# A change to a kernel

A Trainium2 kernel in Tile for eight cores. Each change is traced through the code before it is run; then its result is given, and at the end why.

## The inputs

From the reference program:

~~~python
D_MODEL = 1024
BATCH = 1
SEQ = 1024
DEPTH = 1
CONV_CH = D_MODEL
CONV_K = 31
HEAD_DIM = 128
N_HEADS = D_MODEL // HEAD_DIM
DELTA_W = N_HEADS * HEAD_DIM
SHORT_CONV = 5
N_DIR = 2
CHUNK = 64
D_FF = -(-8 * D_MODEL // (3 * 256)) * 256
PLE_DIM = 256
NORM_EPS = 1e-6
LN_EPS = 1e-5
IN_SIZES = (CONV_CH, CONV_CH, DELTA_W, DELTA_W, DELTA_W, DELTA_W,
            N_DIR * N_HEADS, N_DIR * N_HEADS, D_MODEL, D_MODEL)
IN_TOTAL = sum(IN_SIZES)
kernel_name = "hybrid_conformer_gdn_parallel_block"
_drawn_inputs = setup_float32
def setup_float32(seed: int = 0) -> dict:
    key = jax.random.key(0)
    ks = jax.random.split(key, 32)
    f32 = jnp.float32
    def nrm(k, shape, fan_in):
        return jax.random.normal(k, shape, f32) * (fan_in ** -0.5)
    def gain(k, shape):
        return 1.0 + 0.05 * jax.random.normal(k, shape, f32)
    def small(k, shape):
        return 0.01 * jax.random.normal(k, shape, f32)
    a_log = jnp.log(jax.random.uniform(ks[10], (DEPTH, N_DIR, N_HEADS), f32, 1.0, 16.0))
    dt = jnp.exp(jax.random.uniform(ks[11], (DEPTH, N_DIR, N_HEADS), f32,
                                    float(np.log(1e-3)), float(np.log(1e-1))))
    dt_bias = dt + jnp.log(-jnp.expm1(-dt))
    return {
        "x": jax.random.normal(ks[0], (BATCH, SEQ, D_MODEL), f32),
        "p": jax.random.normal(ks[1], (DEPTH, BATCH, SEQ, PLE_DIM), f32),
        "g_mix": gain(ks[2], (DEPTH, D_MODEL)),
        "w_in": nrm(ks[3], (DEPTH, D_MODEL, IN_TOTAL), D_MODEL),
        "conv_dw_w": nrm(ks[4], (DEPTH, CONV_K, CONV_CH), CONV_K),
        "conv_dw_b": small(ks[5], (DEPTH, CONV_CH)),
        "conv_ln_g": gain(ks[6], (DEPTH, CONV_CH)),
        "conv_ln_b": small(ks[7], (DEPTH, CONV_CH)),
        "w_conv_out": nrm(ks[8], (DEPTH, CONV_CH, D_MODEL), CONV_CH),
        "qkv_conv_w": nrm(ks[9], (DEPTH, SHORT_CONV, 3 * DELTA_W), SHORT_CONV),
        "a_log": a_log,
        "dt_bias": dt_bias,
        "delta_norm_g": gain(ks[12], (DEPTH, HEAD_DIM)),
        "w_delta_out": nrm(ks[13], (DEPTH, DELTA_W, D_MODEL), DELTA_W),
        "w_o": nrm(ks[14], (DEPTH, D_MODEL, D_MODEL), D_MODEL),
        "g_ffn": gain(ks[15], (DEPTH, D_MODEL)),
        "w_gate_up": nrm(ks[16], (DEPTH, D_MODEL, 2 * D_FF), D_MODEL),
        "w_down": nrm(ks[17], (DEPTH, D_FF, D_MODEL), D_FF),
        "g_pl": gain(ks[18], (DEPTH, D_MODEL)),
        "w_pl_gate": nrm(ks[19], (DEPTH, D_MODEL, D_MODEL), D_MODEL),
        "w_pl_proj": nrm(ks[20], (DEPTH, PLE_DIM, D_MODEL), PLE_DIM),
        "g_pl_proj": gain(ks[21], (DEPTH, D_MODEL)),
        "g_final": gain(ks[22], (D_MODEL,)),
    }
def setup_float32(seed=0):
    import zlib
    import numpy as np
    out = dict(_drawn_inputs(seed))
    spreads = {}
    factors = {'conv_dw_b': 8.0,
     'conv_ln_g': 2.96,
     'conv_ln_b': 28.544,
     'delta_norm_g': 4.071,
     'g_pl': 25.42,
     'g_pl_proj': 9.307,
     'g_ffn': 2.696}
    for name, (base, spread) in spreads.items():
        noise = np.random.default_rng([zlib.crc32(name.encode()), seed]).standard_normal(out[name].shape)
        drawn = base * np.exp(spread * noise) if base else spread * noise
        out[name] = __import__('jax').numpy.asarray(drawn.astype(out[name].dtype))
    for name, factor in factors.items():
        out[name] = (out[name] * factor).astype(out[name].dtype)
    return out
def setup_inputs():
    return {k: jnp.asarray(v).astype(jnp.bfloat16) for k, v in setup_float32(0).items()}
~~~

## The kernel

This version passes the check below. Parts that the changes do not touch are left out, as marked.

~~~python
import random
from contextlib import ExitStack
from concourse import mybir, bass
from concourse.libnrt import PhysicalAddress, get_dma_mask_from_physical, logical_to_physical_core_id
from concourse.masks import make_identity
BF = mybir.dt.bfloat16
F32 = mybir.dt.float32
I32 = mybir.dt.int32
A = mybir.AluOpType
ACTF = mybir.ActivationFunctionType
R = ("core_a", "core_b", "hbm")
def input_shard_spec():
    return {
        "conv_dw_w": (None, None, R),
        "conv_dw_b": (None, R),
        "a_log": (None, None, R),
        "dt_bias": (None, None, R),
        "p": (None, None, R, None),
    }
KB = 1024
LIVES = {}
def _life(names, size, a, b):
    for n in names.split():
        LIVES[n] = (size, a, b)
# ... lines 25 to 117 left out
_life("vraw", 2 * KB, 1, 4)
_life("wsa wsb wz hT", 2 * KB, 0, 6)
LIVES["hT"] = (16 * KB, 0, 6)
_life("Xc", 8448, 4, 7)
_life("cpad", 2112, 4, 7)
_life("wsa wsb wz zs", 2 * KB, 0, 7)
_life("zs", 2 * KB, 4, 7)
LIVES["hT"] = (16 * KB, 0, 7)
_life("raw0 raw1 tb", 2 * KB, 1, 6)
_life("tb", 2 * KB, 4, 6)
_life("sendc", 2 * KB, 4, 7)
_life("sendg", 4 * KB, 4, 8)
_life("gotc", 2 * KB, 5, 8)
_life("gotg", 4 * KB, 5, 8)
_life("osq oz dg", 2 * KB, 7, 7)
_life("ident4", KB, 0, 7)
_life("rr", 2 * KB, 7, 7)
del LIVES["rr"], LIVES["send1"], LIVES["got1"]
_life("ptok pT", 512, 10, 10)
_life("wpp", 4 * KB, 10, 10)
_life("gpp", 2 * KB, 10, 10)
_life("gfin", 2 * KB, 10, 12)
_life("plr scr3", 4 * KB, 10, 10)
_life("pl", 4 * KB, 10, 12)
_life("rB", 512, 9, 10)
del LIVES["raw2"], LIVES["raw3"], LIVES["raw4"]
WEND = [8] * 4 + [9] * 2 + [10] * 11 + [11] * 6 + [12] * 2
WSTART = []
BUDGET = 192 * KB
LIMIT = 184 * KB
def _starts():
    use = [sum(v[0] for v in LIVES.values() if v[1] <= p <= v[2]) for p in range(14)]
    lo = 2
    for i in range(25):
        while lo < WEND[i] and any(use[p] + 8 * KB > LIMIT for p in range(lo, WEND[i] + 1)):
            lo += 1
        WSTART.append(lo)
        for p in range(lo, WEND[i] + 1):
            use[p] += 8 * KB
        LIVES[f"w{i}"] = (8 * KB, lo, WEND[i])
_starts()
def _place():
    rnd = random.Random(1)
    for attempt in range(400):
        key = {n: (v[0] * (1 + v[2] - v[1])) * (1.0 if attempt == 0 else rnd.uniform(0.3, 1.7)) for n, v in LIVES.items()}
        done, off, top = [], {}, 0
        for n in sorted(LIVES, key=lambda n: (-key[n], n)):
            sz, a, b = LIVES[n]
            sz = -(-sz // 64) * 64
            busy = sorted((o, o + s) for o, s, a2, b2 in done if not (b2 < a or b < a2))
            o = 0
            for lo, hi in busy:
# ... lines 170 to 178 left out
class ActSets:
    def __init__(self, tc):
        self.tc, self.nc = tc, tc.nc
        self.prev_load = None
        self.cur = []
    def _dep(self, later, earlier):
        self.tc.add_manual_dep(
            later.ins, earlier.ins.name,
            mybir.DependencyInfo(mybir.DependencyClass.NoSync, mybir.DependencyReason.DATA),
            reason="activation table order")
    def switch(self, name):
        ld = self.nc.scalar.preload_act_table_set(name)
        for i in self.cur:
            self._dep(ld, i)
        if self.prev_load is not None and not self.cur:
            self._dep(ld, self.prev_load)
        self.prev_load = ld
        self.cur = []
    def __call__(self, out, in_, func, **kw):
        i = self.nc.scalar.activation(out=out, in_=in_, func=func, **kw)
        if self.prev_load is not None:
            self._dep(i, self.prev_load)
        self.cur.append(i)
        return i
def kernel(tc, ins, outs):
    nc = tc.nc
    G8 = [list(range(8))]
    sp, act, dve, pool_e, pe = nc.sync, nc.scalar, nc.vector, nc.gpsimd, nc.tensor
    pid = nc.sync.partition_id()
    LNEXP, SILU = "natural_log_exp_and_others", "silu_and_others"
    st = ActSets(tc)
# ... lines 210 to 212 left out
    with es:
        const = es.enter_context(tc.sbuf_pool(name="const", bufs=1))
        ps = es.enter_context(tc.psum_pool(name="ps", bufs=6))
        big = es.enter_context(tc.sbuf_pool(name="big", bufs=1))
        offs = _place()
        def T(name, shape, dt, bufs=1):
            if name in offs:
                return big.tile(shape, dt, name=name, tag=name, bufs=bufs, offset=offs[name])
            return const.tile(shape, dt, name=name, tag=name, bufs=bufs)
        def bank(dt=F32, tag="g", shape=None):
            return ps.tile(shape or [128, 512], dt, tag=tag, bufs={"g": 5, "f": 2, "s": 1}[tag], name=tag)
        xs_in = [T(f"x{i}", [128, 1024], BF) for i in range(8)]
        gmixb = T("gmixb", [128, 1024], BF)
        prm_rows = T("prm_rows", [80, 128], BF)
        dtb = T("dtb", [128, 2], BF)
        alb = T("alb", [128, 2], BF)
        def seg(off, name):
            t = T(name, [128, 8, 128], BF)
            sp.dma_start(out=t[:], in_=wi[:, bass.ds(pid * 128 + off, 128)].rearrange("(k p) c -> p k c", p=128))
            return t
# ... lines 233 to 242 left out
        for s in range(3):
            sp.dma_start(out=prm_rows[32 + 5 * s:37 + 5 * s, :], in_=ins["qkv_conv_w"][0][:, bass.ds(pid * 128 + 1024 * s, 128)])
        sp.dma_start(out=prm_rows[31:32, :], in_=ins["conv_dw_b"][:, :])
        sp.dma_start(out=prm_rows[47:48, :], in_=ins["delta_norm_g"][:, :])
        for nm, r0 in (("conv_ln_g", 48), ("conv_ln_b", 56), ("g_ffn", 64), ("g_pl", 72)):
            sp.dma_start(out=prm_rows[r0:r0 + 8, :], in_=ins[nm][0].rearrange("(k c) -> k c", c=128))
        sp.dma_start(out=wab[:], in_=wi[:, 6144:6176].rearrange("(k p) c -> p k c", p=128))
        sp.dma_start(out=dtb[:], in_=ins["dt_bias"][0].rearrange("d o -> (d o)").partition_broadcast(128))
        sp.dma_start(out=alb[:], in_=ins["a_log"][0].rearrange("d o -> (d o)").partition_broadcast(128))
        sp.dma_start(out=tap_rows[0:7, :, :], in_=ins["conv_dw_w"][0][0:28, :].rearrange("(m j) c -> m j c", j=4))
        sp.dma_start(out=tap_rows[7:8, 0:3, :], in_=ins["conv_dw_w"][0][28:31, :].rearrange("(m j) c -> m j c", j=3))
        wv = seg(4096, "wv")
        wz = seg(5120, "wz")
        wgb = seg(1024, "wgb")
        wga = seg(0, "wga")
        wsa = seg(6176, "wsa")
        wsb = seg(7200, "wsb")
        H = [slice(0, 512), slice(512, 1024)]
        W = {}
        def behind(first, later):
            tc.add_manual_dep(later.ins, first.ins.name, mybir.DependencyInfo(mybir.DependencyClass.NoSync, mybir.DependencyReason.DATA), reason="issue order")
        def gate(i, dep):
            if dep is not None:
                tc.add_manual_dep(i.ins, dep.ins.name, mybir.DependencyInfo(mybir.DependencyClass.Sync, mybir.DependencyReason.DATA), reason="load behind an exchange")
        def stage(n, dep=None):
            for i in range(25):
                if WSTART[i] != n:
                    continue
                t = T(f"w{i}", [128, 4096], BF)
                if i < 6 or i >= 23:
                    name = ["w_conv_out", "w_delta_out", "w_o"][i // 2] if i < 6 else "w_pl_gate"
                    hf = i % 2 if i < 6 else i - 23
                    v = t[:].rearrange("p (k n) -> p k n", k=8)
                    gate(sp.dma_start(out=v, in_=ins[name][0][:, hf * 512:(hf + 1) * 512].rearrange("(k p) n -> p k n", p=128)), dep)
                elif i < 17:
                    c = i - 6
                    v = t[:].rearrange("p (k g n) -> p k g n", k=8, g=2)
                    for g in range(2):
                        gate(sp.dma_start(out=v[:, :, g, :], in_=ins["w_gate_up"][0][:, g * 2816 + c * 256: g * 2816 + (c + 1) * 256].rearrange("(k p) n -> p k n", p=128)), dep)
                else:
                    c = i - 17
                    m = 4 if c < 5 else 2
                    v = t[:].rearrange("p (k n) -> p k n", k=4)
                    gate(sp.dma_start(out=v[:, 0:m, :], in_=ins["w_down"][0][c * 512:c * 512 + m * 128, :].rearrange("(k p) n -> p k n", p=128)), dep)
                W[i] = v
        identb = const.tile([128, 128], BF, name="identb")
        make_identity(nc, identb[:])
        identf = const.tile([128, 128], F32, name="identf")
        pool_e.tensor_copy(out=identf[:], in_=identb[:])
        onesb = const.tile([128, 128], BF, name="onesb")
        dve.memset(onesb[:], 1.0)
        onesd = const.tile([128, 128], BF, name="onesd")
        dve.memset(onesd[:], 1.0 / 1024.0)
        onesf = const.tile([128, 128], F32, name="onesf")
        dve.memset(onesf[:], 1.0)
        cst = const.tile([128, 4], F32, name="cst")
        dve.memset(cst[:, 0:1], 1e-6)
        dve.memset(cst[:, 1:2], 1e-5)
        dve.memset(cst[:, 2:3], 1.0)
        dve.memset(cst[:, 3:4], -0.5)
        def rpow(out, in_):
            pool_e.tensor_scalar(out=out, in0=in_, scalar1=1e-6, scalar2=None, op0=A.add)
            pool_e.tensor_tensor(out=out, in0=out, in1=cst[:, 3:4], op=A.pow)
        ms = T("ms", [128, 8], F32)
        rinv = T("rinv", [128, 8], F32)
        hT = T("hT", [128, 8, 1024], BF)
        scr = T("scr", [128, 1024], BF)
        scr2 = T("scr2", [128, 1024], BF)
        st.switch(LNEXP)
        for i2 in range(0, 8, 2):
            for i in (i2, i2 + 1):
                if i % 2 == 0:
                    act.activation(out=scr[:], in_=xs_in[i][:], func=ACTF.Square, scale=1.0 / 32.0, accum_out=ms[:, i:i + 1])
                else:
                    dve.scalar_tensor_tensor(out=scr2[:], in0=xs_in[i][:], scalar=1.0 / 1024.0, in1=xs_in[i][:], op0=A.mult, op1=A.mult, accum_out=ms[:, i:i + 1])
            st(rinv[:, i2:i2 + 2], ms[:, i2:i2 + 2], ACTF.Ln, bias=cst[:, 0:1])
            st(rinv[:, i2:i2 + 2], rinv[:, i2:i2 + 2], ACTF.Exp, scale=-0.5)
            for i in (i2, i2 + 1):
                dve.tensor_scalar(out=xs_in[i][:], in0=xs_in[i][:], scalar1=rinv[:, i:i + 1], scalar2=None, op0=A.mult)
                dve.tensor_tensor(out=xs_in[i][:], in0=xs_in[i][:], in1=gmixb[:], op=A.mult)
                tp = bank(BF, "g", [128, 8, 128])
                for k in range(8):
                    pe.transpose(tp[:, k, :], xs_in[i][:, k * 128:(k + 1) * 128], identb[:])
                act.copy(out=hT[:, :, i * 128:(i + 1) * 128], in_=tp[:])
        pp = bank(BF, "s", [128, 112])
        pe.transpose(pp[:, 0:80], prm_rows[:], identb[0:80, 0:80])
        tap2 = T("tap2", [8, 4, 4, 32], BF)
        pool_e.tensor_copy(out=tap2[:], in_=tap_rows[:].rearrange("p j (c i) -> p c j i", c=4))
        for c in range(4):
            pe.transpose(pp[:, 80 + c * 8:88 + c * 8], tap2[:, c].rearrange("p j i -> p (j i)"), identb[0:8, 0:8])
        prm = const.tile([128, 80], F32, name="prm")
        dve.tensor_copy(out=prm[:], in_=pp[:, 0:80])
# ... lines 335 to 337 left out
        for t in range(15):
            dve.tensor_scalar(out=dsc[:, t, :], in0=identb[:], scalar1=prm[:, 32 + t:33 + t], scalar2=None, op0=A.mult)
        ij = T("ij", [128, 128], I32)
        pool_e.iota(ij[:], pattern=[[-1, 128]], base=0, channel_multiplier=1)
# ... lines 342 to 348 left out
        NEG = -30000.0
# ... lines 350 to 367 left out
        stage(1)
        def proj(w, hf, tag="g"):
            o = bank(tag=tag)
            for k in range(8):
                pe.matmul(o[:], w[:, k, :], hT[:, k, hf * 512:(hf + 1) * 512], start=(k == 0), stop=(k == 7))
            return o
# ... lines 374 to 377 left out
        U = T("U", [128, 4, 8], F32)
# ... lines 379 to 384 left out
        AU = T("AU", [128, 4, 8], F32)
# ... lines 386 to 394 left out
        GG = bank(F32, "s", [128, 4, 8])
# ... lines 396 to 398 left out
        GS = T("GS", [128, 4, 8], F32)
# ... lines 400 to 412 left out
        for hf in range(2):
# ... lines 414 to 427 left out
        for hf in range(2):
            act.copy(out=pads[2][:, 2 + hf * 512:514 + hf * 512], in_=proj(wv, hf, "f")[:])
        for hf in range(2):
# ... lines 431 to 436 left out
        raws = []
# ... lines 438 to 468 left out
        with tc.high_priority(offset=4000):
# ... lines 470 to 477 left out
            XP = T("XPt", [128, 5, 2, 8], F32)
# ... lines 479 to 489 left out
            EX = T("EX", [128, 5, 16], F32)
            st(EX[:].rearrange("p a b -> p (a b)"), XP[:].rearrange("p a b c -> p (a b c)"), ACTF.Exp)
            RC = T("RC", [128, 3, 2, 16], BF)
# ... lines 493 to 498 left out
            RCT = T("RCT", [96, 128], BF)
            rct_copy = dve.tensor_copy(out=RCT[:], in_=rtp[:])
        stage(3)
        with tc.high_priority(offset=4000):
# ... lines 503 to 506 left out
            KQ = T("KQ", [128, 16, 2, 128], BF)
            for g in range(4):
                pool_e.tensor_copy(out=Xg[g][:].rearrange("p a b c -> p (a b) c"), in_=identb[:].unsqueeze(1).broadcast_to([128, 8, 128]))
            for kind in (0, 1):
                for hf in range(2):
# ... lines 512 to 516 left out
                    for d in range(2):
# ... lines 518 to 523 left out
                        E = T("E", [128, 512], BF, bufs=2)
# ... lines 525 to 531 left out
        with tc.high_priority(offset=4000):
            st(vtok[:], vraw[:], ACTF.Silu)
        stage(4)
        with tc.high_priority(offset=4000):
            for l in range(7):
                b = 1 << l
                for g in range(4):
# ... lines 539 to 542 left out
                    P = Pb[g][l % 2]
# ... lines 544 to 553 left out
                for g in range(4):
# ... lines 555 to 558 left out
                    P = Pb[g][l % 2]
# ... lines 560 to 568 left out
                    if l < 6:
                        (dve.tensor_copy if g == 3 else act.copy)(out=x4[:, 0, :, f, :], in_=o4[:, 0])
                    (dve.tensor_copy if g == 1 else act.copy)(out=x4[:, 1, :, s_, :], in_=o4[:, 1])
        with tc.high_priority(offset=4000):
            VK = T("VK", [128, 16, 2, 128], BF)
            DQ = T("DQ", [128, 16, 128], BF)
            for j in range(16):
                c = j % 8
                behind(rct_copy, dve.tensor_scalar(out=VK[:, j, 0, :], in0=vtok[:, c, :], scalar1=EX[:, 4, j:j + 1], scalar2=None, op0=A.mult))
                behind(rct_copy, dve.tensor_scalar(out=VK[:, j, 1, :], in0=ktok[:, c, :], scalar1=EX[:, 0, j:j + 1], scalar2=-1.0, op0=A.mult, op1=A.mult))
                behind(e_exp[3], act.activation(out=KQ[:, j, 0, :], in_=ktok[:, c, :], func=ACTF.Copy, scale=EX[:, 2, j:j + 1]))
                pool_e.tensor_scalar(out=DQ[:, j, :], in0=identb[:], scalar1=EX[:, 1, j:j + 1], scalar2=None, op0=A.mult)
        zs = T("zs", [128, 1024], BF)
        cpad = T("cpad", [128, 1056], BF)
        pool_e.memset(cpad[:, 0:15], 0.0)
        pool_e.memset(cpad[:, 1039:1056], 0.0)
        sendc = T("sendc", [128, 8, 128], BF)
        sendg = T("sendg", [128, 8, 2, 128], BF)
        send2 = T("send2", [128, 8, 128], BF)
        tb = T("tb", [128, 1024], BF)
        st(tb[:], raws[0][:], ACTF.Tanh, scale=0.5)
        dve.scalar_tensor_tensor(out=cpad[:, 15:1039], in0=tb[:], scalar=1.0, in1=raws[1][:], op0=A.add, op1=A.mult)
        Xc = T("Xc", [128, 4, 1056], BF)
        for c in range(4):
            for j in range(4):
                sp.dma_start(out=Xc[32 * j:32 * j + 32, c, 0:1052], in_=cpad[32 * c:32 * c + 32, j:j + 1052])
        for hf in range(2):
            st(zs[:, H[hf]], proj(wz, hf, "f")[:], ACTF.Silu)
        dve.tensor_scalar(out=zs[:], in0=zs[:], scalar1=prm[:, 47:48], scalar2=None, op0=A.mult)
        for hf in range(2):
            o = bank(tag="f")
            for m in range(8):
                for c in range(4):
                    pe.matmul(o[32 * c:32 * c + 32, :], wcv[:, c * 8 + m, :], Xc[:, c, 4 * m + hf * 512:4 * m + hf * 512 + 512], start=(m == 0), stop=(m == 7), tile_position=(0, 32 * c))
            dve.tensor_scalar(out=sendc[:, hf * 4:hf * 4 + 4, :], in0=o[:].rearrange("p (a b) -> p a b", a=4), scalar1=prm[:, 31:32], scalar2=None, op0=A.add)
        stage(5)
        xown = T("xown", [128, 1024], BF)
        sp.dma_start(out=xown[:], in_=x[bass.ds(pid * 128, 128), :])
        gotc = T("gotc", [128, 8, 128], BF)
        with tc.collective(replica_groups=G8, shared_outs=[gotc[:]], sems=1) as cc:
            (r,) = cc.sems
            n = cc.remote_dma_broadcast_einops(gotc[:], sendc[:], remote_sem=r, rearrange="R P S F -> S P R F")
            cc.wait_inc(r, n, acquire=[gotc[:]])
        for g, w in ((0, wsa), (1, wsb)):
            for hf in range(2):
                st(sendg[:, hf * 4:hf * 4 + 4, g, :], proj(w, hf, "f")[:].rearrange("p (a b) -> p a b", a=4), ACTF.Tanh, scale=0.5)
        cv = gotc[:]
        mp = bank(F32, "f", [128, 128])
        for k in range(8):
            pe.matmul(mp[:], onesd[:], gotc[:, k, :], start=(k == 0), stop=(k == 7))
        xc = T("xc", [128, 8, 128], BF)
        dve.tensor_tensor(out=xc[:], in0=cv, in1=mp[:].unsqueeze(1).broadcast_to([128, 8, 128]), op=A.subtract)
        xsq = T("xsq", [128, 8, 128], BF)
        dve.tensor_tensor(out=xsq[:], in0=xc[:], in1=xc[:], op=A.mult)
        vp = bank(F32, "f", [128, 1])
        for k in range(8):
            pe.matmul(vp[:], xsq[:, k, :], onesd[:, 0:1], start=(k == 0), stop=(k == 7))
        vcol = T("vcol", [128, 2], F32)
        rsd = T("rsd", [128, 128], F32)
        dve.tensor_scalar(out=vcol[:, 0:1], in0=vp[:], scalar1=1e-5, scalar2=None, op0=A.add)
        pool_e.tensor_tensor(out=vcol[:, 1:2], in0=vcol[:, 0:1], in1=cst[:, 3:4], op=A.pow)
        dve.tensor_scalar(out=rsd[:], in0=identf[:], scalar1=vcol[:, 1:2], scalar2=None, op0=A.mult)
        rp = bank(F32, "f", [128, 128])
        pe.matmul(rp[:], onesf[:], rsd[:], start=True, stop=True)
        dve.tensor_tensor(out=xc[:], in0=xc[:], in1=rp[:].unsqueeze(1).broadcast_to([128, 8, 128]), op=A.mult)
        cn = T("cn", [128, 8, 128], BF)
        for k in range(8):
            st(cn[:, k, :], xc[:, k, :], ACTF.Silu, scale=prm[:, 48 + k:49 + k], bias=prm[:, 56 + k:57 + k])
        t1 = T("t1", [128, 8, 128], F32)
        yT = T("yT", [128, 8, 128], BF)
        first_mm = {}
        def chmajor(w, src, hf, tag="g"):
            o = bank(tag=tag)
            for n4 in range(4):
                for k in range(8):
                    mm = pe.matmul(o[:, n4 * 128:(n4 + 1) * 128], W[w[hf]][:, k, n4 * 128:(n4 + 1) * 128], src[:, k, :], start=(n4 == 0 and k == 0), stop=(k == 7), skip_group_check=True)
                    first_mm.setdefault(w[hf], mm)
            return o[:].rearrange("p (a b) -> p a b", a=4)
        for hf in range(2):
            act.copy(out=t1[:, hf * 4:hf * 4 + 4, :], in_=chmajor((0, 1), cn, hf, "f"))
        stage(6)
        with tc.high_priority(offset=4000):
            UW = T("UW", [128, 16, 2, 128], BF)
            AQ = T("AQ", [128, 16, 2, 128], BF)
            order = []
            for i in range(4):
                order += [(0, 2 * i), (1, 6 - 2 * i)]
            def make_aq(n, d, c):
                j = d * 8 + c
                o2 = bank()
                o2v = o2[:].rearrange("p (e a b) -> p e a b", e=2, a=2)
                for e in range(2):
                    pe.matmul(o2v[:, e, 1], qtok[:, c + e, :], DQ[:, j + e, :], start=(e == 0), stop=False, skip_group_check=True)
                for e in range(2):
                    pe.matmul(o2v[:, e], UW[:, j + e, 1, :], KQ[:, j + e], start=False, stop=True, skip_group_check=True)
                (dve.tensor_copy if n % 2 else act.copy)(out=AQ[:, j:j + 2], in_=o2v)
            for n, (d, c) in enumerate(order):
                j = d * 8 + c
                g, m = d * 2 + c // 4, c % 4
                o = bank()
                for e in range(2):
                    pe.matmul(o[:, e * 256:(e + 1) * 256], Xg[g][:, 1, m + e, :], VK[:, j + e].rearrange("p a b -> p (a b)"), start=(e == 0), stop=True, skip_group_check=True)
                ov = o[:].rearrange("p (e a b) -> p e a b", e=2, a=2)
                (act.copy if n % 2 else dve.tensor_copy)(out=UW[:, j:j + 2], in_=ov)
                if n >= 2:
                    make_aq(n - 2, *order[n - 2])
            for n in (6, 7):
                make_aq(n, *order[n])
        stage(7)
        with tc.high_priority(offset=4000):
            S = [T(f"S{d}", [128, 8, 128], BF) for d in range(2)]
            for step in range(7):
                for d in range(2):
                    c = step if d == 0 else 7 - step
                    cn = c + 1 if d == 0 else c - 1
                    j = d * 8 + c
                    o = bank(F32, "g", [128, 128])
                    pe.matmul(o[:], KQ[:, j, 0, :], UW[:, j, 0, :], start=True, stop=(step == 0))
                    if step:
                        pe.matmul(o[:], AQ[:, j, 0, :], S[d][:, c, :], start=False, stop=True)
                    if step:
                        dve.scalar_tensor_tensor(out=S[d][:, cn, :], in0=S[d][:, c, :], scalar=EX[:, 3, j:j + 1], in1=o[:], op0=A.mult, op1=A.add)
                    else:
                        act.copy(out=S[d][:, cn, :], in_=o[:])
        with tc.high_priority(offset=4000):
            for hf in range(2):
                o = bank()
                for c4 in range(4):
                    c = hf * 4 + c4
                    first = c4 == 0
                    oc = o[:, c4 * 128:(c4 + 1) * 128]
                    for d in range(2):
                        j = d * 8 + c
                        pe.matmul(oc, UW[:, j, 0, :], KQ[:, j, 1, :], start=first, stop=False, skip_group_check=True)
                        first = False
                        if not (c == 0 and d == 0) and not (c == 7 and d == 1):
                            pe.matmul(oc, S[d][:, c, :], AQ[:, j, 1, :], start=False, stop=True, skip_group_check=True)
                osq = T("osq", [128, 512], BF, bufs=2)
                act.activation(out=osq[:], in_=o[:], func=ACTF.Square)
                sso = bank(F32, "g", [128, 4])
                for c4 in range(4):
                    pe.matmul(sso[:, c4:c4 + 1], osq[:, c4 * 128:(c4 + 1) * 128], onesb[:, 0:1], start=(c4 == 0), stop=True, skip_group_check=True)
                orr = T("orr", [128, 2, 4], F32, bufs=2)
                dve.tensor_scalar(out=orr[:, 0, :], in0=sso[:], scalar1=1.0 / 128.0, scalar2=1e-6, op0=A.mult, op1=A.add)
                pool_e.tensor_tensor(out=orr[:, 1, :], in0=orr[:, 0, :], in1=cst[:, 3:4].broadcast_to([128, 4]), op=A.pow)
                oz = T("oz", [128, 512], F32)
                dve.tensor_tensor(out=oz[:], in0=o[:], in1=zs[:, hf * 512:(hf + 1) * 512], op=A.mult)
                dg = T("dg", [128, 4, 128], BF, bufs=2)
                dve.tensor_tensor(out=dg[:], in0=ident4[:], in1=orr[:, 1, :].unsqueeze(2).broadcast_to([128, 4, 128]), op=A.mult)
                rbo = bank()
                pe.matmul(rbo[:], onesb[:], dg[:].rearrange("p a b -> p (a b)"), start=True, stop=True)
                dve.tensor_tensor(out=send2[:, hf * 4:hf * 4 + 4, :], in0=oz[:].rearrange("p (a b) -> p a b", a=4), in1=rbo[:].rearrange("p (a b) -> p a b", a=4), op=A.mult)
        gotg = T("gotg", [128, 8, 2, 128], BF)
        with tc.collective(replica_groups=G8, shared_outs=[gotg[:]], sems=1) as cc:
            (r,) = cc.sems
            n = cc.remote_dma_broadcast_einops(gotg[:].rearrange("p r a b -> p r (a b)"), sendg[:].rearrange("p r a b -> p r (a b)"), remote_sem=r, rearrange="R P S F -> S P R F")
            cc.wait_inc(r, n, acquire=[gotg[:]])
        dve.scalar_tensor_tensor(out=t1[:], in0=gotg[:, :, 0, :], scalar=1.0, in1=t1[:], op0=A.add, op1=A.mult)
        got2 = T("got2", [128, 8, 128], BF)
        with tc.collective(replica_groups=G8, shared_outs=[got2[:]], sems=1) as cc:
            (r,) = cc.sems
            n = cc.remote_dma_broadcast_einops(got2[:], send2[:], remote_sem=r, rearrange="R P S F -> S P R F")
            cc.wait_inc(r, n, acquire=[got2[:]])
        for hf in range(2):
            o = chmajor((2, 3), got2, hf)
            if hf == 0:
                gate_mm = first_mm[2]
                stage(8, gate_mm)
            t2 = T("t2", [128, 4, 128], F32, bufs=2)
            dve.scalar_tensor_tensor(out=t2[:], in0=gotg[:, hf * 4:hf * 4 + 4, 1, :], scalar=1.0, in1=o, op0=A.add, op1=A.mult)
            dve.tensor_tensor(out=yT[:, hf * 4:hf * 4 + 4, :], in0=t1[:, hf * 4:hf * 4 + 4, :], in1=t2[:], op=A.add)
        stage(9)
        xr2 = T("xr2", [128, 1024], F32)
        nst = T("nst", [128, 3, 4], F32)
        def half_T(hf, gcol, dst, i):
            hb = T("hb", [128, 512], BF, bufs=2)
            act.copy(out=hb[:], in_=xr2[:, H[hf]])
            sq = T("sqs", [128, 512], F32, bufs=2)
            act.activation(out=sq[:], in_=xr2[:, H[hf]], func=ACTF.Square, scale=1.0 / 32.0, accum_out=nst[:, i, hf:hf + 1])
            tp = bank(BF, "g", [128, 4, 128])
            for k in range(4):
                pe.transpose(tp[:, k, :], hb[:, k * 128:(k + 1) * 128], identb[:])
            dve.tensor_tensor(out=dst[:, hf * 4:hf * 4 + 4, :], in0=tp[:], in1=prm[:, gcol + hf * 4:gcol + hf * 4 + 4].unsqueeze(2).broadcast_to([128, 4, 128]), op=A.mult)
        def rstd(i):
            pool_e.tensor_scalar(out=nst[:, i, 2:3], in0=nst[:, i, 0:1], scalar1=nst[:, i, 1:2], scalar2=1e-6, op0=A.add, op1=A.add)
            pool_e.tensor_tensor(out=nst[:, i, 3:4], in0=nst[:, i, 2:3], in1=cst[:, 3:4], op=A.pow)
            return nst[:, i, 3:4]
        h2 = T("h2", [128, 8, 128], BF)
        for hf in range(2):
            o = bank()
            for k in range(8):
                pe.matmul(o[:], yT[:, k, :], W[4 + hf][:, k, :], start=(k == 0), stop=(k == 7))
            dve.scalar_tensor_tensor(out=xr2[:, H[hf]], in0=o[:], scalar=0.5, in1=xown[:, H[hf]], op0=A.mult, op1=A.add)
            half_T(hf, 64, h2, 0)
        r0 = rstd(0)
        rdg = T("rdg", [128, 128], F32)
        dve.tensor_scalar(out=rdg[:], in0=identf[:], scalar1=r0, scalar2=None, op0=A.mult)
        rB = T("rB", [128, 128], F32)
        rb = bank(F32, "s", [128, 128])
        pe.matmul(rb[:], onesf[:], rdg[:], start=True, stop=True)
        act.copy(out=rB[:], in_=rb[:])
        stage(10)
        ptok = T("ptok", [128, 256], BF)
        sp.dma_start(out=ptok[:], in_=ins["p"][0][0])
        wpp = T("wpp", [128, 2, 1024], BF)
        sp.dma_start(out=wpp[:], in_=ins["w_pl_proj"][0].rearrange("(k p) n -> p k n", p=128))
        gpp = T("gpp", [128, 1024], BF)
        sp.dma_start(out=gpp[:], in_=ins["g_pl_proj"][0].partition_broadcast(128))
        gfin = T("gfin", [128, 1024], BF)
        sp.dma_start(out=gfin[:], in_=ins["g_final"][:].partition_broadcast(128))
        hh = T("hh", [128, 22, 128], BF)
        for c in range(11):
            o = bank()
            ov = o[:].rearrange("p (g a b) -> p g a b", g=2, a=2)
            first = True
            for g in range(2):
# ... lines 785 to 787 left out
                        first = False
            gu = T("gu", [128, 2, 2, 128], F32, bufs=3)
            dve.tensor_tensor(out=gu[:].rearrange("p g a b -> p (g a) b"), in0=o[:].rearrange("p (x b) -> p x b", b=128), in1=rB[:].unsqueeze(1).broadcast_to([128, 4, 128]), op=A.mult)
            sg = T("sg", [128, 2, 128], F32, bufs=3)
            st(sg[:], gu[:, 0], ACTF.Silu)
            dve.tensor_tensor(out=hh[:, 2 * c:2 * c + 2, :], in0=gu[:, 1], in1=sg[:], op=A.mult)
        tp = bank(BF, "f", [128, 2, 128])
        for k in range(2):
            pe.transpose(tp[:, k, :], ptok[:, k * 128:(k + 1) * 128], identb[:])
        pT = T("pT", [128, 2, 128], BF)
        act.copy(out=pT[:], in_=tp[:])
        plr = T("plr", [128, 1024], F32)
        pss = T("pss", [128, 2], F32)
        scr3 = T("scr3", [128, 1024], F32)
        for hf in range(2):
            o = bank(tag="f")
            for k in range(2):
                pe.matmul(o[:], pT[:, k, :], wpp[:, k, hf * 512:(hf + 1) * 512], start=(k == 0), stop=(k == 1))
            act.copy(out=plr[:, hf * 512:(hf + 1) * 512], in_=o[:])
        act.activation(out=scr3[:], in_=plr[:], func=ACTF.Square, scale=1.0 / 32.0, accum_out=pss[:, 0:1])
        rpow(pss[:, 1:2], pss[:, 0:1])
        pl = T("pl", [128, 1024], F32)
        dve.tensor_scalar(out=pss[:, 1:2], in0=pss[:, 1:2], scalar1=0.5, scalar2=None, op0=A.mult)
        dve.scalar_tensor_tensor(out=pl[:], in0=plr[:], scalar=pss[:, 1:2], in1=gpp[:], op0=A.mult, op1=A.mult)
        stage(11)
        h3 = T("h3", [128, 8, 128], BF)
        for hf in range(2):
            o = bank()
            for f in range(22):
                pe.matmul(o[:], hh[:, f, :], W[17 + f // 4][:, f % 4, H[hf]], start=(f == 0), stop=(f == 21))
            dve.tensor_tensor(out=xr2[:, H[hf]], in0=o[:], in1=xr2[:, H[hf]], op=A.add)
            half_T(hf, 72, h3, 1)
            dve.tensor_tensor(out=xr2[:, H[hf]], in0=xr2[:, H[hf]], in1=pl[:, H[hf]], op=A.add)
# ... lines 821 to 825 left out
        for hf in range(2):
# ... lines 827 to 841 left out
        NP = 4
# ... lines 843 to 862 left out
~~~

## The check

Each version is built for the chip and then run in the instruction-level simulator with its race detector on. The run must end, and the outputs must be finite and agree with the reference within bounds. A version can fail by a data race, a semaphore race, a deadlock, NaN or inf, wrong values, a read of memory that it has not written, or a refusal by the build. The simulator fills memory that was never written with NaN and refuses most reads of bytes that still belong to an earlier tile. Tile gives a tile its slot at its first write; tiles of one tag take their slots in the order in which the code first writes them, while other ready work may be reordered; a deadlock over slots is found when the kernel is built. The race detector takes semaphore waits and drains, with what follows from them, as order. Queue order serves between TensorE's matmuls and transposes, except in the row-tile case below; on another engine it does not order a compute instruction's write after an earlier compute instruction's read, whatever the distance. It also counts as data races, when nothing orders them, two engines on one PSUM bank and 32-partition quadrant, reads included; two matmuls from different row tiles of one tiling mode into one bank and quadrant; and two Pool instructions in which different Q7 cores both read or both write the same 16 partitions, the cores being counted from each operand's start partition. A wait on an engine's compute instruction covers its earlier compute instructions. Most reads of SBUF or PSUM bytes last written under another tensor's name are refused, padding included.

## Change 1, to the kernel above

~~~diff
--- before.py
+++ after.py
@@ -140,6 +140,14 @@
 _life("plr scr3", 4 * KB, 10, 10)
 _life("pl", 4 * KB, 10, 12)
 _life("rB", 512, 9, 10)
+_life("VK", 8 * KB, 4, 7)
+del LIVES["UW"], LIVES["tb"]
+_life("AQ", 8 * KB, 6, 7)
+_life("sendg gotg", 4 * KB, 8, 8)
+_life("xc xsq cn", 2 * KB, 6, 8)
+_life("t1", 4 * KB, 8, 8)
+_life("yT xown", 2 * KB, 8, 9)
+_life("rsd", 512, 6, 8)
 del LIVES["raw2"], LIVES["raw3"], LIVES["raw4"]
 WEND = [8] * 4 + [9] * 2 + [10] * 11 + [11] * 6 + [12] * 2
 WSTART = []
@@ -264,7 +272,17 @@
         def gate(i, dep):
             if dep is not None:
                 tc.add_manual_dep(i.ins, dep.ins.name, mybir.DependencyInfo(mybir.DependencyClass.Sync, mybir.DependencyReason.DATA), reason="load behind an exchange")
+        gates = {}
+        prev_w = []
+        def wload(out, in_, dep):
+            i = sp.dma_start(out=out, in_=in_)
+            if dep is not None:
+                gate(i, dep)
+            if prev_w:
+                behind(prev_w[-1], i)
+            prev_w.append(i)
         def stage(n, dep=None):
+            dep = gates.get("late") if n > 8 else dep
             for i in range(25):
                 if WSTART[i] != n:
                     continue
@@ -273,17 +291,17 @@
                     name = ["w_conv_out", "w_delta_out", "w_o"][i // 2] if i < 6 else "w_pl_gate"
                     hf = i % 2 if i < 6 else i - 23
                     v = t[:].rearrange("p (k n) -> p k n", k=8)
-                    gate(sp.dma_start(out=v, in_=ins[name][0][:, hf * 512:(hf + 1) * 512].rearrange("(k p) n -> p k n", p=128)), dep)
+                    wload(v, ins[name][0][:, hf * 512:(hf + 1) * 512].rearrange("(k p) n -> p k n", p=128), dep)
                 elif i < 17:
                     c = i - 6
                     v = t[:].rearrange("p (k g n) -> p k g n", k=8, g=2)
                     for g in range(2):
-                        gate(sp.dma_start(out=v[:, :, g, :], in_=ins["w_gate_up"][0][:, g * 2816 + c * 256: g * 2816 + (c + 1) * 256].rearrange("(k p) n -> p k n", p=128)), dep)
+                        wload(v[:, :, g, :], ins["w_gate_up"][0][:, g * 2816 + c * 256: g * 2816 + (c + 1) * 256].rearrange("(k p) n -> p k n", p=128), dep)
                 else:
                     c = i - 17
                     m = 4 if c < 5 else 2
                     v = t[:].rearrange("p (k n) -> p k n", k=4)
-                    gate(sp.dma_start(out=v[:, 0:m, :], in_=ins["w_down"][0][c * 512:c * 512 + m * 128, :].rearrange("(k p) n -> p k n", p=128)), dep)
+                    wload(v[:, 0:m, :], ins["w_down"][0][c * 512:c * 512 + m * 128, :].rearrange("(k p) n -> p k n", p=128), dep)
                 W[i] = v
         identb = const.tile([128, 128], BF, name="identb")
         make_identity(nc, identb[:])
@@ -309,21 +327,26 @@
         scr = T("scr", [128, 1024], BF)
         scr2 = T("scr2", [128, 1024], BF)
         st.switch(LNEXP)
-        for i2 in range(0, 8, 2):
-            for i in (i2, i2 + 1):
-                if i % 2 == 0:
-                    act.activation(out=scr[:], in_=xs_in[i][:], func=ACTF.Square, scale=1.0 / 32.0, accum_out=ms[:, i:i + 1])
-                else:
-                    dve.scalar_tensor_tensor(out=scr2[:], in0=xs_in[i][:], scalar=1.0 / 1024.0, in1=xs_in[i][:], op0=A.mult, op1=A.mult, accum_out=ms[:, i:i + 1])
-            st(rinv[:, i2:i2 + 2], ms[:, i2:i2 + 2], ACTF.Ln, bias=cst[:, 0:1])
-            st(rinv[:, i2:i2 + 2], rinv[:, i2:i2 + 2], ACTF.Exp, scale=-0.5)
-            for i in (i2, i2 + 1):
-                dve.tensor_scalar(out=xs_in[i][:], in0=xs_in[i][:], scalar1=rinv[:, i:i + 1], scalar2=None, op0=A.mult)
-                dve.tensor_tensor(out=xs_in[i][:], in0=xs_in[i][:], in1=gmixb[:], op=A.mult)
-                tp = bank(BF, "g", [128, 8, 128])
-                for k in range(8):
-                    pe.transpose(tp[:, k, :], xs_in[i][:, k * 128:(k + 1) * 128], identb[:])
-                act.copy(out=hT[:, :, i * 128:(i + 1) * 128], in_=tp[:])
+        def x_square(i):
+            if i % 2 == 0:
+                act.activation(out=scr[:], in_=xs_in[i][:], func=ACTF.Square, scale=1.0 / 32.0, accum_out=ms[:, i:i + 1])
+            else:
+                dve.scalar_tensor_tensor(out=scr2[:], in0=xs_in[i][:], scalar=1.0 / 1024.0, in1=xs_in[i][:], op0=A.mult, op1=A.mult, accum_out=ms[:, i:i + 1])
+        with tc.high_priority(offset=4000):
+            for i in range(4):
+                x_square(i)
+            for i2 in range(0, 8, 2):
+                st(rinv[:, i2:i2 + 2], ms[:, i2:i2 + 2], ACTF.Ln, bias=cst[:, 0:1])
+                st(rinv[:, i2:i2 + 2], rinv[:, i2:i2 + 2], ACTF.Exp, scale=-0.5)
+                for i in (i2, i2 + 1):
+                    dve.tensor_scalar(out=xs_in[i][:], in0=xs_in[i][:], scalar1=rinv[:, i:i + 1], scalar2=None, op0=A.mult)
+                    dve.tensor_tensor(out=xs_in[i][:], in0=xs_in[i][:], in1=gmixb[:], op=A.mult)
+                    if i + 4 < 8:
+                        x_square(i + 4)
+                    tp = bank(BF, "g", [128, 8, 128])
+                    for k in range(8):
+                        pe.transpose(tp[:, k, :], xs_in[i][:, k * 128:(k + 1) * 128], identb[:])
+                    act.copy(out=hT[:, :, i * 128:(i + 1) * 128], in_=tp[:])
         pp = bank(BF, "s", [128, 112])
         pe.transpose(pp[:, 0:80], prm_rows[:], identb[0:80, 0:80])
         tap2 = T("tap2", [8, 4, 4, 32], BF)
@@ -583,9 +606,8 @@
         pool_e.memset(cpad[:, 0:15], 0.0)
         pool_e.memset(cpad[:, 1039:1056], 0.0)
         sendc = T("sendc", [128, 8, 128], BF)
-        sendg = T("sendg", [128, 8, 2, 128], BF)
         send2 = T("send2", [128, 8, 128], BF)
-        tb = T("tb", [128, 1024], BF)
+        tb = raws[0]
         st(tb[:], raws[0][:], ACTF.Tanh, scale=0.5)
         dve.scalar_tensor_tensor(out=cpad[:, 15:1039], in0=tb[:], scalar=1.0, in1=raws[1][:], op0=A.add, op1=A.mult)
         Xc = T("Xc", [128, 4, 1056], BF)
@@ -602,25 +624,20 @@
                     pe.matmul(o[32 * c:32 * c + 32, :], wcv[:, c * 8 + m, :], Xc[:, c, 4 * m + hf * 512:4 * m + hf * 512 + 512], start=(m == 0), stop=(m == 7), tile_position=(0, 32 * c))
             dve.tensor_scalar(out=sendc[:, hf * 4:hf * 4 + 4, :], in0=o[:].rearrange("p (a b) -> p a b", a=4), scalar1=prm[:, 31:32], scalar2=None, op0=A.add)
         stage(5)
-        xown = T("xown", [128, 1024], BF)
-        sp.dma_start(out=xown[:], in_=x[bass.ds(pid * 128, 128), :])
         gotc = T("gotc", [128, 8, 128], BF)
         with tc.collective(replica_groups=G8, shared_outs=[gotc[:]], sems=1) as cc:
             (r,) = cc.sems
             n = cc.remote_dma_broadcast_einops(gotc[:], sendc[:], remote_sem=r, rearrange="R P S F -> S P R F")
             cc.wait_inc(r, n, acquire=[gotc[:]])
-        for g, w in ((0, wsa), (1, wsb)):
-            for hf in range(2):
-                st(sendg[:, hf * 4:hf * 4 + 4, g, :], proj(w, hf, "f")[:].rearrange("p (a b) -> p a b", a=4), ACTF.Tanh, scale=0.5)
         cv = gotc[:]
-        mp = bank(F32, "f", [128, 128])
+        mp = bank(F32, "s", [128, 128])
         for k in range(8):
             pe.matmul(mp[:], onesd[:], gotc[:, k, :], start=(k == 0), stop=(k == 7))
         xc = T("xc", [128, 8, 128], BF)
         dve.tensor_tensor(out=xc[:], in0=cv, in1=mp[:].unsqueeze(1).broadcast_to([128, 8, 128]), op=A.subtract)
         xsq = T("xsq", [128, 8, 128], BF)
         dve.tensor_tensor(out=xsq[:], in0=xc[:], in1=xc[:], op=A.mult)
-        vp = bank(F32, "f", [128, 1])
+        vp = bank(F32, "s", [128, 1])
         for k in range(8):
             pe.matmul(vp[:], xsq[:, k, :], onesd[:, 0:1], start=(k == 0), stop=(k == 7))
         vcol = T("vcol", [128, 2], F32)
@@ -628,14 +645,19 @@
         dve.tensor_scalar(out=vcol[:, 0:1], in0=vp[:], scalar1=1e-5, scalar2=None, op0=A.add)
         pool_e.tensor_tensor(out=vcol[:, 1:2], in0=vcol[:, 0:1], in1=cst[:, 3:4], op=A.pow)
         dve.tensor_scalar(out=rsd[:], in0=identf[:], scalar1=vcol[:, 1:2], scalar2=None, op0=A.mult)
-        rp = bank(F32, "f", [128, 128])
+        rp = bank(F32, "s", [128, 128])
         pe.matmul(rp[:], onesf[:], rsd[:], start=True, stop=True)
         dve.tensor_tensor(out=xc[:], in0=xc[:], in1=rp[:].unsqueeze(1).broadcast_to([128, 8, 128]), op=A.mult)
+        sendg = T("sendg", [128, 8, 2, 128], BF)
+        for g, w in ((0, wsa), (1, wsb)):
+            for hf in range(2):
+                st(sendg[:, hf * 4:hf * 4 + 4, g, :], proj(w, hf, "f")[:].rearrange("p (a b) -> p a b", a=4), ACTF.Tanh, scale=0.5)
         cn = T("cn", [128, 8, 128], BF)
         for k in range(8):
             st(cn[:, k, :], xc[:, k, :], ACTF.Silu, scale=prm[:, 48 + k:49 + k], bias=prm[:, 56 + k:57 + k])
         t1 = T("t1", [128, 8, 128], F32)
         yT = T("yT", [128, 8, 128], BF)
+        xown = T("xown", [128, 1024], BF)
         first_mm = {}
         def chmajor(w, src, hf, tag="g"):
             o = bank(tag=tag)
@@ -648,7 +670,7 @@
             act.copy(out=t1[:, hf * 4:hf * 4 + 4, :], in_=chmajor((0, 1), cn, hf, "f"))
         stage(6)
         with tc.high_priority(offset=4000):
-            UW = T("UW", [128, 16, 2, 128], BF)
+            UW = VK
             AQ = T("AQ", [128, 16, 2, 128], BF)
             order = []
             for i in range(4):
@@ -732,7 +754,8 @@
         for hf in range(2):
             o = chmajor((2, 3), got2, hf)
             if hf == 0:
-                gate_mm = first_mm[2]
+                gate_mm = gates["late"] = first_mm[2]
+                wload(xown[:], x[bass.ds(pid * 128, 128), :], gate_mm)
                 stage(8, gate_mm)
             t2 = T("t2", [128, 4, 128], F32, bufs=2)
             dve.scalar_tensor_tensor(out=t2[:], in0=gotg[:, hf * 4:hf * 4 + 4, 1, :], scalar=1.0, in1=o, op0=A.add, op1=A.mult)
@@ -768,14 +791,6 @@
         pe.matmul(rb[:], onesf[:], rdg[:], start=True, stop=True)
         act.copy(out=rB[:], in_=rb[:])
         stage(10)
-        ptok = T("ptok", [128, 256], BF)
-        sp.dma_start(out=ptok[:], in_=ins["p"][0][0])
-        wpp = T("wpp", [128, 2, 1024], BF)
-        sp.dma_start(out=wpp[:], in_=ins["w_pl_proj"][0].rearrange("(k p) n -> p k n", p=128))
-        gpp = T("gpp", [128, 1024], BF)
-        sp.dma_start(out=gpp[:], in_=ins["g_pl_proj"][0].partition_broadcast(128))
-        gfin = T("gfin", [128, 1024], BF)
-        sp.dma_start(out=gfin[:], in_=ins["g_final"][:].partition_broadcast(128))
         hh = T("hh", [128, 22, 128], BF)
         for c in range(11):
             o = bank()
@@ -791,6 +806,14 @@
             sg = T("sg", [128, 2, 128], F32, bufs=3)
             st(sg[:], gu[:, 0], ACTF.Silu)
             dve.tensor_tensor(out=hh[:, 2 * c:2 * c + 2, :], in0=gu[:, 1], in1=sg[:], op=A.mult)
+        ptok = T("ptok", [128, 256], BF)
+        wload(ptok[:], ins["p"][0][0], gate_mm)
+        wpp = T("wpp", [128, 2, 1024], BF)
+        wload(wpp[:], ins["w_pl_proj"][0].rearrange("(k p) n -> p k n", p=128), gate_mm)
+        gpp = T("gpp", [128, 1024], BF)
+        wload(gpp[:], ins["g_pl_proj"][0].partition_broadcast(128), gate_mm)
+        gfin = T("gfin", [128, 1024], BF)
+        wload(gfin[:], ins["g_final"][:].partition_broadcast(128), gate_mm)
         tp = bank(BF, "f", [128, 2, 128])
         for k in range(2):
             pe.transpose(tp[:, k, :], ptok[:, k * 128:(k + 1) * 128], identb[:])
~~~

### Trace

1. Inventory.
 - `_life` block: `VK` 8 KB over 4..7, `UW` and `tb` deleted, `AQ` 6..7, `sendg gotg` and `t1` 8..8, `xc xsq cn rsd` 6..8, `yT xown` 8..9.
 - `wload`: weight loads take an optional Sync gate and a NoSync edge on the previous load. `stage(n>8)` takes `gates["late"]`.
 - Norm prologue: `x_square(i)` runs four tiles ahead, at high priority. It touches `scr`, `scr2`, `ms`, `rinv`, `xs_in`, `hT` and tag "g".
 - `tb = raws[0]`. The `sendg` declaration and its Tanh work move after `rsd` and the `rp` multiply.
 - `mp`, `vp`, `rp` move from tag "f" to tag "s" (one buffer).
 - `UW = VK`.
 - `xown` is loaded after the first `got2` matmul.
 - `ptok`, `wpp`, `gpp`, `gfin` are loaded after the `hh` loop, gated.

2. Prologue. Does any `ms` column get read before its write?
 - Before the loop, `x_square(0..3)` fills columns 0..3. Trip i2=0 reads 0:2, and its body issues `x_square(4)` and `(5)`. Trip i2=2 reads 2:4 and issues 6 and 7. Trip i2=4 reads 4:6, and i2=6 reads 6:8. All are written earlier in the code.
 - Is any square taken of normalised data? `x_square(i + 4)` at i=0 reads `xs_in[4]`, first scaled in trip i2=4. At i=3 it reads `xs_in[7]`, scaled in trip i2=6. At i=4 the test `i + 4 < 8` is false. The squares see raw x.
 - `scr` is rewritten by ACT only and `scr2` by DVE only, through tracked tiles, so Tile places the waits. The values equal the old ones.

3. `tb = raws[0]`. The lines are `st(tb[:], raws[0][:], ACTF.Tanh, scale=0.5)` and then the DVE op reading `tb[:]` and `raws[1][:]`. The Tanh is elementwise over identical addresses, SBUF to SBUF. No printed line reads `raws[0]` later. The lines filling `raws` are left out. The last printed name for `raw0 raw1` is 1..6, so its space covers the new use, and the bytes keep one tensor name.

4. `UW = VK`. Does an overwritten chunk get read as its old value?
 - First trip, order (0,0): j=0. The matmuls read `VK[:, 0]` and `VK[:, 1]` into `o`, and `UW[:, 0:2]` is then written from `o`. The copy depends on both matmuls through PSUM.
 - Second, (1,6): j=14, chunks 14 and 15. A middle trip, n=4, is (0,4): j=4, chunks 4 and 5. Last, (1,0): j=8, chunks 8 and 9. The pairs are 0,14,2,12,4,10,6,8, all disjoint.
 - `make_aq(n-2)` reads `UW[:, j+e, 1]` only for pairs already rewritten. The shape [128,16,2,128] BF matches, so the later reads `UW[:, j, 0, :]` see U. `VK` over 4..7 reaches the last such reader, which belongs to stage 7.

5. Tag "s". Can one buffer block itself?
 - `mp` is read last by the subtract giving `xc`. `vp` starts from `xsq`, which needs `xc`, so `mp` is free. `vp` is read last into `vcol`, and `rp` needs `rsd` from `vcol`, so `vp` is free. `rp` is read by the multiply into `xc`. The next user is `rb`, after the exchanges.
 - Earlier users `pp` and `GG` end in copies that do not wait for `gotc`. Banks remain 5+2+1 = 8. `mp` holds 512 bytes per partition, within one bank. The group starts are complete: `start=(k == 0)`, with one group per tile.

6. Tag "f". After the convolution it now serves four `proj` banks for `sendg`, then `chmajor((0, 1), ...)`. The delta path uses `bank()` = "g" only (`o`, `o2`, `sso`, `rbo`). Hence a `sendg` Tanh waiting for space can hold both "f" banks without stopping AQ, S or `send2`.

7. Space lives against code order. `sendg`, `gotg` and `t1` are declared 8..8, but `sendg` and `t1` are written in code before `AQ` and `S`. `_place` may therefore give them bytes of a 6..7 or 7..7 tile.
 - Could `t1` take its slot before such a tile? `t1` is freed only after the `yT` add, which needs `got2`, hence `send2`, hence S. That order would be a cycle.
 - `t1` is written from `chmajor((0, 1), cn, ...)`. It requires the whole `gotc` exchange, the statistics chain and eight Silus, and its "f" banks come after the four `sendg` ones. AQ, S and the output loop run at `high_priority(offset=4000)`.
 - For `sendg`, the Tanh needs `hT`, `wsa` and space, but not the `gotc` exchange. If it took AQ's bytes first, AQ would wait for the `gotg` exchange. That exchange needs `gotg`'s own bytes.
 - Whether these pairs overlap is decided by offsets whose inputs (lines 25 to 117, part of `_place`) are left out. The printed lines do not establish an overlap. The question stays open as a build-time deadlock risk, never a silent clobber, because overlapping tiles wait for release.

8. Weight availability. `chmajor((0, 1))` needs `W[0]` and `W[1]` before `stage(6)`, and `chmajor((2, 3))` needs 2 before `stage(8)` and 3 only after it.
 - `_starts` works on phase sums. From the printed lives, `sendg` leaves phases 4..7 (−4 KB) and `tb` leaves 4..6 (−2 KB). `UW` folds into `VK`, and phase 8 has the same `sendg` and `gotg`.
 - The old lives of `xc`, `t1`, `xown` and `VK` are left out, so exact starts cannot be formed. The visible direction is toward earlier starts.

9. Load chain. Does a queue edge close a cycle?
 - The edge order is stages 1..7, `xown`, stage 8, 9, 10, `ptok`..`gfin`, 11. Everything from `xown` on waits for `first_mm[2]`, which needs `got2` and w2. w2 must be staged before, so it is ahead of the gate.
 - Stage 1..7 loads carry no gate: `dep` is None, since `gates` is read only for n > 8. A weight alive at 8 cannot share bytes with an 8..8 tile, so these loads do not wait on `t1` or `gotg`.
 - Stage 10 loads precede `ptok`, and the `hh` loop needs nothing from `ptok`. Stage 11 loads may reuse `ptok`, `wpp` or `gpp` bytes, freed by `pl`, whose inputs come earlier in the chain.
 - `gates["late"]` is set before `stage(8, gate_mm)`, so it exists for stages 9 to 11.

10. `xown`. The load line is `wload(xown[:], x[bass.ds(pid * 128, 128), :], gate_mm)`. Its first reader is the residual op in the `w_o` loop, later in the code and tracked. It is a plain bf16 DMA from SP, which is legal. `yT` is first written after `got2`, so its 8..9 life is consistent.

11. Exchanges. Those of `gotc`, `gotg` and `got2` each keep their own tile, `sems=1` and `acquire`. `sendg` is written in full (g 0,1 × hf 0,1) before the `gotg` broadcast. The removed Tanh block carried no explicit wait. In the `sendg` Tanhs the input is PSUM and the output SBUF, legal on ACT.

12. Weighing. No printed line yields a race, a wrong value or an unwritten read. The only live doubt is step 7: slots of `sendg`, `gotg` and `t1` taken ahead of delta tiles, which would appear as a deadlock at build. The riskiest new access is the in-place `UW[:, j:j+2]` write over `VK`. It is closed by the copy's dependence on `o`, which both reading matmuls fill. The forecast is a pass, with deadlock as the alternative.

Verdict before the run: it passes the check (chance of passing: 67 in 100).

### Result

The version deadlocked.

~~~text
concourse.bass_interp.DeadlockException: Deadlock detected!
Tile g_1837 (needed by I-1838, InstMatmult from kernel.py::708) is waiting for a slot of tag 'g' (without tag= or offset=, a tile's tag is its name) of pool 'ps' (bufs=5); all of that tag's slots are held by g_1802, g_1809, g_1817, g_1825, g_1833.
Tile S1_1798 (needed by I-1804, InstTensorCopy from kernel.py::714) is waiting for a slot of tag 'S1' (without tag= or offset=, a tile's tag is its name) of pool 'big' (bufs=1); live tiles on the bytes of that tag's free slots: t1_1642.
Tile got2_1925 (needed by I-1926, InstRemoteDMABroadcastHostgenTriggerAnt from kernel.py::750) is waiting for a slot of tag 'got2' (without tag= or offset=, a tile's tag is its name) of pool 'big' (bufs=1); live tiles on the bytes of that tag's free slots: S0_1797.
If the tiles on a line above must be live at the same time, raise bufs= for their tag or give some of them another tag.
If tiles on the same bytes must be live at the same time, give one of them other bytes, for example with offset= or a larger ring window.
Core 0, ins I-1811, InstMatmult from kernel.py::710 deadlocked waiting for instruction I-1804, InstTensorCopy from kernel.py::714 to complete in instruction I-1811
Core 0, ins I-1812, InstTensorScalarPtr from kernel.py::712 deadlocked waiting for instruction I-1811, InstMatmult from kernel.py::710 to complete in instruction I-1812
Core 0, ins I-1812, InstTensorScalarPtr from kernel.py::712 deadlocked waiting for instruction I-1804, InstTensorCopy from kernel.py::714 to complete in instruction I-1812
Core 0, ins I-1819, InstMatmult from kernel.py::710 deadlocked waiting for instruction I-1812, InstTensorScalarPtr from kernel.py::712 to complete in instruction I-1819
Core 0, ins I-1820, InstTensorScalarPtr from kernel.py::712 deadlocked waiting for instruction I-1819, InstMatmult from kernel.py::710 to complete in instruction I-1820
[cut]
~~~

## Trying a fix

Step 7 found this fault: I-1804 (line 714) needs S1_1798, whose bytes live t1_1642 holds. got2_1925, wanted by I-1926, waits for S0_1797. `t1` and `sendg` need first writes after the 6..7 tiles; moving code keeps their 8..8 lives, and `cn` follows because the scan rebinds it.

~~~diff
--- before.py
+++ after.py
@@ -649,11 +649,4 @@
         pe.matmul(rp[:], onesf[:], rsd[:], start=True, stop=True)
         dve.tensor_tensor(out=xc[:], in0=xc[:], in1=rp[:].unsqueeze(1).broadcast_to([128, 8, 128]), op=A.mult)
-        sendg = T("sendg", [128, 8, 2, 128], BF)
-        for g, w in ((0, wsa), (1, wsb)):
-            for hf in range(2):
-                st(sendg[:, hf * 4:hf * 4 + 4, g, :], proj(w, hf, "f")[:].rearrange("p (a b) -> p a b", a=4), ACTF.Tanh, scale=0.5)
-        cn = T("cn", [128, 8, 128], BF)
-        for k in range(8):
-            st(cn[:, k, :], xc[:, k, :], ACTF.Silu, scale=prm[:, 48 + k:49 + k], bias=prm[:, 56 + k:57 + k])
         t1 = T("t1", [128, 8, 128], F32)
         yT = T("yT", [128, 8, 128], BF)
@@ -667,6 +660,4 @@
                     first_mm.setdefault(w[hf], mm)
             return o[:].rearrange("p (a b) -> p a b", a=4)
-        for hf in range(2):
-            act.copy(out=t1[:, hf * 4:hf * 4 + 4, :], in_=chmajor((0, 1), cn, hf, "f"))
         stage(6)
         with tc.high_priority(offset=4000):
@@ -741,4 +732,13 @@
                 pe.matmul(rbo[:], onesb[:], dg[:].rearrange("p a b -> p (a b)"), start=True, stop=True)
                 dve.tensor_tensor(out=send2[:, hf * 4:hf * 4 + 4, :], in0=oz[:].rearrange("p (a b) -> p a b", a=4), in1=rbo[:].rearrange("p (a b) -> p a b", a=4), op=A.mult)
+        sendg = T("sendg", [128, 8, 2, 128], BF)
+        for g, w in ((0, wsa), (1, wsb)):
+            for hf in range(2):
+                st(sendg[:, hf * 4:hf * 4 + 4, g, :], proj(w, hf, "f")[:].rearrange("p (a b) -> p a b", a=4), ACTF.Tanh, scale=0.5)
+        cn = T("cn", [128, 8, 128], BF)
+        for k in range(8):
+            st(cn[:, k, :], xc[:, k, :], ACTF.Silu, scale=prm[:, 48 + k:49 + k], bias=prm[:, 56 + k:57 + k])
+        for hf in range(2):
+            act.copy(out=t1[:, hf * 4:hf * 4 + 4, :], in_=chmajor((0, 1), cn, hf, "f"))
         gotg = T("gotg", [128, 8, 2, 128], BF)
         with tc.collective(replica_groups=G8, shared_outs=[gotg[:]], sems=1) as cc:
~~~

With both blocks after the output loop, `t1` waits for the last use of `S1` instead of the reverse, and `sendg` comes after every 6..7 tile. Offsets and weight starts do not change, and `hT`, `wsa` and `wsb` live through phase 7. The order of users of tags "f" and "s" stays the same. The remaining risk is a later cycle hidden by this one, in left-out lives or in the gated loads; it looks smaller than the chance of a pass. Chance of passing: 83 in 100.

The patched version passed the check.

The pass confirms that writing `t1` after the scan removes the cycle; the patched version was not run on a chip. The patch cures the fault for the check and keeps the 8..8 lives. Moving `sendg` and the Silus was not tested alone, and no message blamed `sendg`. `t1` gives up its overlap with the scan. `xc`, `xsq` and `rsd`, declared 6..8 but written before `stage(6)`, deserve the same look.

## Why change 1 failed

Of tiles placed by offset that overlap, Tile keeps the first writes in program order, each waiting for the last use of the tiles written earlier on its bytes. That is the settled slot rule. A life that starts after its tile's first write lets this wait run backwards where the bytes overlap. Before the change a left-out life of `t1`, likely one that covered its early copies, kept its bytes away from the scan's tiles.

On a chip. The build stops while the instructions are being ordered, so no program exists and nothing reaches a chip.

The trace in hindsight. Step 7 reached the right cycle, "hence `send2`, hence S", but left it open, and step 12 forecast a pass over it. It leaned on `high_priority(offset=4000)` and on the longer chain ahead of t1. Neither could help: between overlapping tiles the order of first writes follows the code, and priority does not change it.

The printed code showed that the life and the position disagree: 8..8 against a first write before `stage(6)`, with S used only under `stage(7)`. The exact offset was not computable, but step 12 treated a plainly false phase declaration as a mere doubt and ranked a pass above it.

Step 7's second suspicion, `sendg` at 8..8 but written before AQ, is not named by the message. The patched version writes it after the `send2` loop and keeps its life, so it no longer comes before AQ. One mismatch stays, and step 7 missed it: the `proj` calls that feed `sendg` still read `hT`, `wsa` and `wsb`, whose lives end at 7. If `sendg` shared bytes with `hT` or `wsb`, its first Tanh would wait for the last `proj`, and that one needs an "f" bank which this Tanh frees. The pass shows only that the offsets of this version do not close that cycle. Whether it alone would have deadlocked was not run. The `gotg` concern is weaker, since `gotg` is first written after the `send2` loop.

To carry over. When a change narrows a hand-declared phase life, compare its first phase with where the code first writes the tile. If the write comes earlier and the tile's release depends on tiles of the skipped phases that the code first writes after it, expect a slot deadlock wherever their bytes overlap, and do not count on priority to prevent it.
